# A change to a kernel

A Trainium2 kernel in Tile for eight cores. Each change is traced through the code before it is run; then its result is given, and at the end why.

## The inputs

From the reference program:

~~~python
D_MODEL = 1024
BATCH = 1
SEQ = 512
DEPTH = 2
CHUNK = 64
N_HEADS_M = 4
DH_M = 256
W_M = N_HEADS_M * DH_M
CONV_W = 4
N_HEADS_A = 8
DH_A = 128
W_A = N_HEADS_A * DH_A
N_HEADS_IDX = 8
DH_IDX = 64
IDX_W_SCALE = (N_HEADS_IDX ** -0.5) * (DH_IDX ** -0.5)
TOPK_MAX = 256
Q_BLOCK = 128
D_FF = 2816
ROPE_THETA = 10000.0
EPS = 1e-6
NEG = -1e30
FORGET_BIAS_LO = 3.0
FORGET_BIAS_HI = 6.0
SPLITS = (W_M, W_M, W_M, W_M, N_HEADS_M, N_HEADS_M, W_A, DH_A, DH_A,
          N_HEADS_IDX * DH_IDX, N_HEADS_IDX, DH_IDX, D_MODEL, D_MODEL)
N_IN = sum(SPLITS)
OFF_F = 4 * W_M + N_HEADS_M
kernel_name = 'hybrid_mlstm_dsa_sandwich_block'
_drawn_inputs = setup_float32
def setup_float32(seed: int = 0) -> dict:
    key = jax.random.key(0)
    ks = jax.random.split(key, 16)
    def nrm(k, shape, scale):
        return jax.random.normal(k, shape, jnp.float32) * scale
    def gain(k, shape):
        return 1.0 + 0.05 * jax.random.normal(k, shape, jnp.float32)
    b_in = nrm(ks[6], (DEPTH, N_IN), 0.02)
    b_in = b_in.at[:, OFF_F:OFF_F + N_HEADS_M].add(
        jnp.linspace(FORGET_BIAS_LO, FORGET_BIAS_HI, N_HEADS_M, dtype=jnp.float32))
    return {
        'x': nrm(ks[0], (BATCH, SEQ, D_MODEL), 1.0),
        'norm_mix_pre': gain(ks[1], (DEPTH, D_MODEL)),
        'norm_mix_post': gain(ks[2], (DEPTH, D_MODEL)),
        'norm_ffn_pre': gain(ks[3], (DEPTH, D_MODEL)),
        'norm_ffn_post': gain(ks[4], (DEPTH, D_MODEL)),
        'w_in': nrm(ks[5], (DEPTH, D_MODEL, N_IN), D_MODEL ** -0.5),
        'b_in': b_in,
        'conv_qk': nrm(ks[7], (DEPTH, CONV_W, 2 * W_M), CONV_W ** -0.5),
        'norm_mlstm_head': gain(ks[8], (DEPTH, W_M)),
        'norm_idx_k': gain(ks[9], (DEPTH, DH_IDX)),
        'w_branch_mlstm': nrm(ks[10], (DEPTH, W_M, D_MODEL), W_M ** -0.5),
        'w_branch_attn': nrm(ks[11], (DEPTH, W_A, D_MODEL), W_A ** -0.5),
        'w_out': nrm(ks[12], (DEPTH, D_MODEL, D_MODEL), D_MODEL ** -0.5),
        'w_ffn_gate': nrm(ks[13], (DEPTH, D_MODEL, D_FF), D_MODEL ** -0.5),
        'w_ffn_up': nrm(ks[14], (DEPTH, D_MODEL, D_FF), D_MODEL ** -0.5),
        'w_ffn_down': nrm(ks[15], (DEPTH, D_FF, D_MODEL), D_FF ** -0.5),
    }
def setup_float32(seed=0):
    import zlib
    import numpy as np
    out = dict(_drawn_inputs(seed))
    spreads = {}
    factors = {}
    for name, (base, spread) in spreads.items():
        noise = np.random.default_rng([zlib.crc32(name.encode()), seed]).standard_normal(out[name].shape)
        drawn = base * np.exp(spread * noise) if base else spread * noise
        out[name] = __import__('jax').numpy.asarray(drawn.astype(out[name].dtype))
    for name, factor in factors.items():
        out[name] = (out[name] * factor).astype(out[name].dtype)
    return out
def setup_inputs():
    return {k: jnp.asarray(v).astype(jnp.bfloat16) for k, v in setup_float32(0).items()}
~~~

## The kernel

This version passes the check below. Parts that the changes do not touch are left out, as marked.

~~~python
import contextlib
import math
import numpy as np
import ml_dtypes
import concourse.bass as bass
from concourse import mybir
from concourse.replica_groups import get_cc_xor_peer_info
BF = mybir.dt.bfloat16
F32 = mybir.dt.float32
ALU = mybir.AluOpType
ACTF = mybir.ActivationFunctionType
AX = mybir.AxisListType
G8 = [list(range(8))]
S = 512
DEPTH = 2
EPS = 1e-6
NEG = -1e30
OFF_MQ, OFF_MK, OFF_MV, OFF_MO = 0, 1024, 2048, 3072
OFF_IF = 4096
OFF_AQ = 4104
OFF_AK = 5128
OFF_GM = 5968
KVW = 840
IDX_W_SCALE = (8 ** -0.5) * (64 ** -0.5)
C8 = ("core_a", "core_b", "hbm")
CH = [q * 2 + j for j in range(2) for q in range(4)]
def input_shard_spec():
    return {
        "x": (None, C8, None),
        "w_ffn_gate": (None, None, C8),
        "w_ffn_up": (None, None, C8),
        "w_ffn_down": (None, C8, None),
    }
def _rope_table(dim):
    half = dim // 2
    inv = 10000.0 ** (-np.arange(half, dtype=np.float32) / np.float32(half))
    ang = np.arange(S, dtype=np.float32)[:, None] * inv[None, :].astype(np.float32)
    c, s = np.cos(ang).astype(np.float32), np.sin(ang).astype(np.float32)
    return np.concatenate([c, c], 1), np.concatenate([-s, s], 1)
def kernel(tc, ins, outs):
    nc = tc.nc
# ... lines 42 to 46 left out
    eye = np.eye(128, dtype=np.float32)
    f32_np = np.concatenate([
        eye,
        (p[:, None] % 64 == np.arange(64)[None, :]).astype(np.float32),
        np.where(p[:, None] > p[None, :], 1e30, 0.0).astype(np.float32),
        np.roll(eye, 64, axis=0),
    ], 1).astype(np.float32)
    sels = [
        ((p[:, None] // 64 == kh) & (p[:, None] % 64 == hf * 32 + p[None, :] % 32)).astype(np.float32)
        for hf in range(2) for kh in range(2)
    ]
    bf_np = np.concatenate([
        eye, np.full((128, 128), 1.0 / 1024), np.ones((128, 128)), np.full((128, 128), 1.0 / 256),
# ... lines 60 to 62 left out
    NB = bf_np.shape[1]
# ... lines 64 to 82 left out
    ):
        def psum(name, shape=(128, 512)):
            return pp.tile(list(shape), F32, name=name, tag="acc")
        def psum_t(shape, dt, name):
            return pt.tile(shape, dt, name=name, tag="tr")
        def f32w(name, shape=(128, 512)):
            return tp.tile(list(shape), F32, name=name, tag="f32w", bufs=4)
        tiles_of, dgs_of = {}, {}
        def small(name, shape, dt=F32, bufs=2):
            tiles_of[name] = t_ = tp.tile(list(shape), dt, name=name, tag=name, bufs=bufs)
            return t_
        def act_set(name):
            tc.keep_in_program_order(nc.scalar.preload_act_table_set(name))
        def warm(n, w=384):
            for _ in range(n):
                tc.keep_in_program_order(nc.tensor.matmul(idle[:, 0:w], lhsT=EYE, rhs=bc[:, 0:w], start=True, stop=True))
        EXP_SET = "exp_and_others"
        class InOrder:
            def __init__(self):
                self.last = None
            def __getattr__(self, name):
                def issue(*a, **k):
                    with contextlib.ExitStack() as st:
                        if self.last is not None:
                            st.enter_context(tc.issue_after(self.last))
                        r = getattr(nc.gpsimd, name)(*a, **k)
                    self.last = r.ins
                    return r
                return issue
        pool = InOrder()
        MANUAL = {mybir.EngineType.PE, mybir.EngineType.Activation, mybir.EngineType.DVE}
        LN_SET, SILU_SET = "natural_log_exp_and_others", "silu_and_others"
        def exchange(dst, src, pattern, gather, stream):
            with tc.collective(replica_groups=G8, shared_outs=[dst], sems=1, stream=stream) as cc:
                (recv,) = cc.sems
                kw = dict(repeat=pattern) if gather else dict(rearrange=pattern)
                cc.remote_dma_broadcast_einops(dst, src, remote_sem=recv, **kw)
                cc.wait_inc(recv, 16, acquire=[dst])
        def pair_exchange(dst, src, stream):
            with tc.collective(replica_groups=G8, shared_outs=[dst], sems=1, stream=stream) as cc:
                (recv,) = cc.sems
                for arm in tc.SwitchCoreId([mybir.EngineType.Pool], n=128):
                    peer = get_cc_xor_peer_info(arm.logical, 1, node_id_4=arm.node_id_4)
                    cc.remote_dma(dst, src, remote_sem=recv, pid=peer.peer_pid, routing_id=peer.peer_routing_id, dma_engine_mask=peer.peer_dma_mask)
                cc.wait_inc(recv, 16, acquire=[dst])
        def load(dst, src):
            tc.keep_in_program_order(nc.sync.dma_start(out=dst, in_=src))
        def load_cols(dst, src, step):
            for k in range(0, dst.shape[1], step):
                load(dst[:, k:k + step, :], src[:, k:k + step, :])
        x_in = tp.tile([64, 1024], BF, name="x_in", tag="f32w", bufs=4)
        load(x_in[:], ins["x"][0])
        bc = cp.tile([128, NB], BF, name="bc")
        blk = lambda i: bc[:, i * 128:(i + 1) * 128]
        EYE, ONES1024, ONES, ONES256, HEYE = (blk(i) for i in range(5))
        SEL = [[blk(5), blk(6)], [blk(7), blk(8)]]
        ROLL = blk(9)
        CAT, SAT = bc[:, 1280:1792], bc[:, 1792:2304]
        nc.scalar.dma_start(out=bc[:, 0:384], in_=bf_d[:, 0:384])
        idle = pw.tile([128, 512], F32, name="idle", tag="idle")
        grow = cp.tile([64, 128], BF, name="grow")
        rope = cp.tile([128, 384], F32, name="rope")
        CI, SI, CA, SA = rope[:, 0:64], rope[:, 64:128], rope[:, 128:256], rope[:, 256:384]
        nik_all = cp.tile([64, DEPTH, 64], BF, name="nik_all")
        gpid = nc.gpsimd.partition_id()
        for h in range(2):
            pool.dma_start(out=rope[h * 64:(h + 1) * 64, 0:128], in_=rope_d[bass.ds(gpid * 64, 64), 0:128])
        pool.dma_start(out=nik_all[:], in_=ins["norm_idx_k"][:, :].unsqueeze(0).broadcast_to([64, DEPTH, 64]))
        brow = cp.tile([1, DEPTH, KVW + 8], BF, name="brow")
        nc.scalar.dma_start(out=grow[0:16, :], in_=ins["norm_mix_pre"][:, :].rearrange("l (c p) -> (l c) p", p=128))
        fc = cp.tile([128, 448], F32, name="fc")
        EYEF, SELQ, TRIM, SWAP = fc[:, 0:128], fc[:, 128:192], fc[:, 192:320], fc[:, 320:448]
        NORMS = ("norm_mix_pre", "norm_mix_post", "norm_ffn_pre", "norm_ffn_post")
        def indexer_weights(l):
            wl = ins["w_in"][l].rearrange("(k p) c -> p k c", p=128)
            w_kv = wp.tile([128, 8, KVW + 8], BF, name="w_kv")
            load_cols(w_kv[:, :, 256:KVW], wl[:, :, OFF_AK + 256:OFF_AK + KVW], 1)
            load(w_kv[:, :, KVW:KVW + 8], wl[:, :, OFF_IF:OFF_IF + 8])
            return w_kv
        w_kv0 = indexer_weights(0)
        load(brow[:, :, 0:KVW], ins["b_in"][:, OFF_AK:OFF_AK + KVW].unsqueeze(0))
        load(brow[:, :, KVW:KVW + 8], ins["b_in"][:, OFF_IF:OFF_IF + 8].unsqueeze(0))
        ones_row = bc[0:1, 256:384]
        sel = cp.tile([4, 129], F32, name="sel")
        adm = cp.tile([128, 256], F32, name="adm")
        selb = cp.tile([4, 128], BF, name="selb")
        kcs = cp.tile([64, DEPTH, 128], F32, name="kcs")
        NP = 30
        prow = cp.tile([32, 128], BF, name="prow")
        pcol = cp.tile([128, NP], F32, name="pcol")
        gcol = cp.tile([128, 64], F32, name="gcol")
        PR = {}
        epsc = cp.tile([128, 1], F32, name="epsc")
        nc.vector.memset(epsc[:], EPS)
        l16 = cp.tile([128, 1], F32, name="l16")
        nc.vector.memset(l16[:], math.log(16.0))
        leps = cp.tile([128, 1], F32, name="leps")
        nc.vector.memset(leps[:], math.log(EPS / 2))
        ones4 = cp.tile([4, 1], F32, name="ones4")
        nc.vector.memset(ones4[:], 1.0)
        def key_tables(l_, eng):
            n_ = nik_all[:, l_, :]
            eng.tensor_tensor(out=kcs[:, l_, 0:64], in0=CI[0:64], in1=n_, op=ALU.mult)
            eng.tensor_tensor(out=kcs[:, l_, 64:96], in0=SI[0:64, 0:32], in1=n_[:, 32:64], op=ALU.mult)
            eng.tensor_tensor(out=kcs[:, l_, 96:128], in0=SI[0:64, 32:64], in1=n_[:, 0:32], op=ALU.mult)
        pid = nc.sync.partition_id()
        def more_constants():
            load(fc[:, 0:192], f32_d[:, 0:192])
            load(rope[0:64, 128:384], rope_d[bass.ds(pid * 64, 64), 128:384])
        def late_constants(part):
            if part == 0:
                load(sel[:], sel_d[bass.ds(pid, 1), :, :].rearrange("o a b -> (o a) b"))
                for h in range(2):
                    load(adm[h * 64:(h + 1) * 64, :], adm_d[bass.ds(pid, 1), h, :].broadcast_to([64, 256]))
                return
            if part == 1:
                load(bc[:, 1152:NB], bf_d[:, 1152:NB])
                return
            load(nmh[:], ins["norm_mlstm_head"][:, bass.ds(pid * 128, 128)].rearrange("l p -> p l"))
            load(bc[:, 384:1152], bf_d[:, 384:1152])
            load(fc[:, 192:448], f32_d[:, 192:448])
            for i in range(1, 4):
                load(grow[i * 16:(i + 1) * 16, :], ins[NORMS[i]][:, :].rearrange("l (c p) -> (l c) p", p=128))
        def param_rows():
            b_, c_ = ins["b_in"], ins["conv_qk"]
            col_ = bass.ds(pid * 128, 128)
            for l_ in range(DEPTH):
                for a_, nm in enumerate(("mq", "mk", "mv", "mo")):
                    PR[nm, l_, 0] = l_ * 4 + a_
                PR["aq", l_, 0] = 8 + l_
                for a_, nm in enumerate(("gm", "ga")):
                    PR[nm, l_, 0] = 10 + l_ * 2 + a_
                for j_ in range(4):
                    for a_, nm in enumerate(("cq", "ck")):
                        PR[nm, l_, j_] = 14 + l_ * 8 + j_ * 2 + a_
                load(prow[l_ * 4:l_ * 4 + 4, :], b_[l_, 0:4096].rearrange("(a c) -> a c", c=1024)[:, col_])
                load(prow[10 + l_ * 2:12 + l_ * 2, :], b_[l_, OFF_GM:OFF_GM + 2048].rearrange("(a c) -> a c", c=1024)[:, col_])
            load(prow[14:30, :], c_[:, :, :].rearrange("l j (a c) -> (l j a) c", c=1024)[:, col_])
            load(prow[8:10, :], b_[:, bass.ds(OFF_AQ + pid * 128, 128)])
        def param_cols():
            ppr = psum_t([128, NP], BF, "ppr")
            nc.tensor.transpose(ppr[:], prow[0:NP, :], EYE[0:NP, 0:NP])
            nc.scalar.copy(out=pcol[:], in_=ppr[:])
        nmh = cp.tile([128, DEPTH], BF, name="nmh")
        gcol0 = cp.tile([128, 16], F32, name="gcol0")
        def gain_cols(dst, n, copy=nc.vector.tensor_copy):
            pg_ = psum_t([128, n], BF, "pgc")
            nc.tensor.transpose(pg_[:], grow[0:n, :], EYE[0:n, 0:n])
            copy(out=dst[:].rearrange("p (n j q) -> p n j q", j=2, q=4), in_=pg_[:].rearrange("p (n q j) -> p n j q", j=2, q=4))
        def gain(i, l):
            r = i * 16 + l * 8
            src = gcol0 if i == 0 else gcol
            return src[:, r:r + 8].unsqueeze(2).broadcast_to([128, 8, 32])
        def col(*key):
            return pcol[:, PR[key]:PR[key] + 1]
        xT = [ap.tile([128, 8, 32], F32, name=f"xT{hf}") for hf in range(2)]
        px = psum_t([128, 8, 64], BF, "px")
        for kk in range(8):
            nc.tensor.transpose(px[:, kk, :], x_in[:, CH[kk] * 128:(CH[kk] + 1) * 128], EYE[0:64, 0:64])
        for hf in range(2):
            nc.vector.tensor_copy(out=xT[hf][:], in_=px[:, :, hf * 32:(hf + 1) * 32])
        gain_cols(gcol0, 16)
        warm(5, 256)
        def inv_rms(src, hf):
            sq = small(f"sq{hf}", [128, 8, 32], BF, 1)
            nc.scalar.activation(out=sq[:], in_=src, func=ACTF.Square)
            pr = psum_t([128, 32], F32, "pr")
            for kk in range(8):
                nc.tensor.matmul(pr[:], lhsT=ONES1024, rhs=sq[:, kk, :], start=kk == 0, stop=kk == 7)
            ln = small(f"ln{hf}", [128, 32], F32, 1)
            nc.scalar.activation(out=ln[:], in_=pr[:], func=ACTF.Ln, bias=epsc[:])
            rs = small(f"rs{hf}", [128, 32], F32, 1)
            nc.scalar.activation(out=rs[:], in_=ln[:], func=ACTF.Exp, scale=-0.5)
            return rs[:].unsqueeze(1).broadcast_to([128, 8, 32])
        def norm_chain(zT_fn, hf, g_post, g_pre, dst, keep=False):
            if zT_fn is not None:
                zT = zT_fn()
                yield
                zg = small(f"zg{hf}", [128, 8, 32], F32, 1)
                nc.vector.tensor_tensor(out=zg[:], in0=zT, in1=g_post, op=ALU.mult)
                rs = inv_rms(zT, hf)
                nc.vector.tensor_tensor(out=zg[:], in0=zg[:], in1=rs, op=ALU.mult)
                nc.vector.tensor_tensor(out=xT[hf][:], in0=xT[hf][:], in1=zg[:], op=ALU.add)
                yield
            if g_pre is None:
                return
            xg = small(f"xg{hf}", [128, 8, 32], F32, 1)
            (nc.vector if zT_fn is None else nc.gpsimd).tensor_tensor(out=xg[:], in0=xT[hf][:], in1=g_pre, op=ALU.mult)
            rs = inv_rms(xT[hf][:], hf)
            nc.vector.tensor_tensor(out=dst, in0=xg[:], in1=rs, op=ALU.mult)
            if keep:
                nc.vector.tensor_tensor(out=xg[:], in0=xg[:], in1=rs, op=ALU.mult)
        def interleave(gens, order):
            for i_ in order:
                next(gens[i_], None)
            for g_ in gens:
                for _ in g_:
                    pass
        def rope_apply(dst, src, Ct, St, n, d, P0, P1, name, eng=nc.vector):
            h = d // 2
            a = tp.tile([128, n, d], F32, name=f"ra{name}", tag=f"ra{n}_{d}")
            b = tp.tile([128, n, d], F32, name=f"rb{name}", tag=f"rb{n}_{d}")
            P = P1 - P0
            cb = Ct[P0:P1].unsqueeze(1).broadcast_to([P, n, d])
            eng.tensor_tensor(out=a[P0:P1], in0=src, in1=cb, op=ALU.mult)
            s1 = St[P0:P1, 0:h].unsqueeze(1).broadcast_to([P, n, h])
            s2 = St[P0:P1, h:d].unsqueeze(1).broadcast_to([P, n, h])
            eng.tensor_tensor(out=b[P0:P1, :, 0:h], in0=src[:, :, h:d], in1=s1, op=ALU.mult)
            eng.tensor_tensor(out=b[P0:P1, :, h:d], in0=src[:, :, 0:h], in1=s2, op=ALU.mult)
            eng.tensor_tensor(out=dst, in0=a[P0:P1], in1=b[P0:P1], op=ALU.add)
        hT = ap.tile([128, 8, 64], BF, name="hT")
        hTlo = ap.tile([128, 8, 64], BF, name="hTlo")
        def layer_pre(l, hf, h_all, zT_fn=None, g_post=None):
            hp_ = ap.tile([128, 8, 32], BF, name=f"hp{hf}")
            ts = slice(hf * 32, (hf + 1) * 32)
            yield from norm_chain(zT_fn, hf, g_post, gain(0, l), hp_[:], l == 0)
            exchange(h_all[:, hf], hp_[:], "R p k t -> S p R k t", True, f"h{hf}")
            (nc.scalar.copy if l == 0 else nc.vector.tensor_copy)(out=hT[:, :, ts], in_=hp_[:])
            if l == 0:
                nc.vector.tensor_tensor(out=hTlo[:, :, ts], in0=tiles_of[f"xg{hf}"][:], in1=hp_[:], op=ALU.subtract)
        def gathered(name):
            return ap.tile([128, 2, 8, 8, 32], BF, name=name, tag="h_all")
        act_set(LN_SET)
        h_all = gathered("h_all0")
        interleave([layer_pre(0, hf, h_all) for hf in range(2)], [0, 1])
        for l in range(DEPTH):
            hp = l == 0
            wl = ins["w_in"][l].rearrange("(k p) c -> p k c", p=128)
            w_kv = w_kv0 if l == 0 else indexer_weights(l)
            if l == 0:
                more_constants()
# ... lines 314 to 316 left out
            w_m = wp.tile([128, 8, 512], BF, name="w_m", tag="w_m")
            def load_m(i, o):
                load_cols(w_m[:, :, i * 128:(i + 1) * 128], wl[:, :, bass.ds(o + pid * 128, 128)], 2)
# ... lines 320 to 322 left out
            w_ag = wp.tile([128, 8, 384], BF, name="w_ag", tag="w_ag")
            w_aq, w_g = w_ag[:, :, 0:128], w_ag[:, :, 128:384]
            w_bm, w_ba, w_o = (wp.tile([128, 8, 1024], BF, name=n_) for n_ in ("w_bm", "w_ba", "w_o"))
            def load_square(w_, src):
                for k in range(8):
                    for c in range(2):
                        load(w_[:, k, c * 512:(c + 1) * 512], src[l, k * 128:(k + 1) * 128, c * 512:(c + 1) * 512])
            def load_rest():
                load_cols(w_aq, wl[:, :, bass.ds(OFF_AQ + pid * 128, 128)], 2)
                load_m(1, OFF_MK)
                if l == 0:
                    late_constants(1)
                load_m(2, OFF_MV)
                if l == 0:
                    late_constants(2)
                load_m(3, OFF_MO)
                for i in range(2):
                    load_cols(w_g[:, :, i * 128:(i + 1) * 128], wl[:, :, bass.ds(OFF_GM + i * 1024 + pid * 128, 128)], 2)
            def load_squares():
                load_square(w_ba, ins["w_branch_attn"])
                load_square(w_bm, ins["w_branch_mlstm"])
                load_square(w_o, ins["w_out"])
            def load_ffn():
                w_f2 = wp.tile([128, 8, 704], BF, name="w_f2", tag="w_m")
                w_fg, w_fu = w_f2[:, :, 0:352], w_f2[:, :, 352:704]
                load_cols(w_fg, ins["w_ffn_gate"][l].rearrange("(k p) c -> p k c", p=128), 1)
                load_cols(w_fu, ins["w_ffn_up"][l].rearrange("(k p) c -> p k c", p=128), 1)
                w_fd = wp.tile([128, 3, 1024], BF, name="w_fd", tag="w_ag")
                for kt in range(3):
                    r = 128 if kt < 2 else 96
                    for c in range(2):
                        load(w_fd[:r, kt, c * 512:(c + 1) * 512], ins["w_ffn_down"][l, kt * 128:kt * 128 + r, c * 512:(c + 1) * 512])
                return w_fg, w_fu, w_fd
            if l > 0:
                load_squares()
                load_m(0, OFF_MQ)
                load_rest()
            def own_mm(dst, w, c0, c1, n, idx=False):
                srcs = [hT] + ([hTlo] if (hp and idx) else [])
                for si, src in enumerate(srcs):
                    for kk in range(8):
                        for g, c in enumerate((c0, c1)):
                            nc.tensor.matmul(dst[g * 64:(g + 1) * 64], lhsT=src[:, kk, :], rhs=w[:, CH[kk], c:c + n], start=si == 0 and kk == 0, stop=False)
                for g, c in enumerate((c0, c1)):
                    nc.tensor.matmul(dst[g * 64:(g + 1) * 64], lhsT=ones_row[:, 0:64], rhs=brow[0:1, l, c:c + n], start=False, stop=True)
            def proj(name, w, c0):
                ps_ = psum(name)
                for kk in range(8):
                    nc.tensor.matmul(ps_[:], lhsT=w[:, CH[kk], c0:c0 + 128], rhs=h_all[:, :, :, kk, :], start=kk == 0, stop=kk == 7)
                return ps_[:].rearrange("p (h r t) -> p h r t", h=2, t=32)
            def nat(t_):
                return t_.rearrange("p (r h t) -> p h r t", h=2, t=32)
            qkT = ap.tile([128, 2, 2, 512], BF, name="qkT", tag="qkT")
            pres = {}
            def conv_weights(l_):
                for i in range(2):
                    dg = small(f"dg{i}", [128, 4, 128], BF, 1)
                    for j in range(4):
                        pool.tensor_scalar_mul(out=dg[:, j, :], in0=EYE, scalar1=col(("cq", "ck")[i], l_, j))
                    dgs_of[l_, i] = dg
            def qk_evac(i, pq):
                pre = small("pre", [128, 516], BF)
                nc.gpsimd.memset(pre[:, 0:4], 0.0)
                nc.scalar.activation(out=nat(pre[:, 4:516]), in_=pq, func=ACTF.Identity, bias=col(("mq", "mk")[i], l, 0))
                pres[i] = pre
            def qk_conv(i):
                dg, pre = dgs_of[l, i], pres[i]
                pc = psum("pc")
                for j in range(4):
                    nc.tensor.matmul(pc[:], lhsT=dg[:, j, :], rhs=pre[:, 1 + j:513 + j], start=j == 0, stop=j == 3)
                nc.scalar.activation(out=qkT[:, 0, i, :], in_=pc[:], func=ACTF.Silu)
            manual = contextlib.ExitStack()
            manual.enter_context(tc.manual_schedule(engines=MANUAL))
            if l == 0:
                key_tables(0, pool)
            warm(8, 256) if l == 0 else warm(5)
            pki = psum("pki")
            own_mm(pki[:, 0:80], w_kv, 768, 768, 80, idx=True)
            piq = psum("piq")
            own_mm(piq[:, 0:256], w_kv, 256, 512, 256, idx=True)
            ik = pki[0:64, 8:72]
            fsb = small("fsb", [64, 8])
# ... lines 405 to 409 left out
            rsk = small("rsk", [64, 1])
            nc.scalar.activation(out=rsk[:], in_=mv2[:, 1:2], func=ACTF.Ln, bias=epsc[0:64])
            nc.scalar.activation(out=rsk[:], in_=rsk[:], func=ACTF.Exp, scale=-0.5)
            kia = small("kia", [64, 64], F32, 1)
            kib = small("kib", [64, 64], F32, 1)
# ... lines 415 to 419 left out
            ki4 = tp.tile([64, 4, 64], BF, name="ki4")
# ... lines 421 to 432 left out
            NK = 2 if hp else 1
# ... lines 434 to 436 left out
            kip = tp.tile([128, 2, 64], BF, name="kip")
            nc.scalar.copy(out=kip[:, 0:NK], in_=ptk[:, 0:NK])
            kv_all = ap.tile([128, 4, 8, 64], BF, name="kv_all", tag="kv_all")
# ... lines 440 to 445 left out
            if hp:
                qir = tp.tile([128, 4, 64], F32, name="qir", tag="qir")
                rope_apply(qir[:], piq[:, 0:256].rearrange("p (n d) -> p n d", n=4), CI, SI, 4, 64, 0, 128, "qi")
                qi2 = tp.tile([128, 4, 2, 64], BF, name="qi2")
                nc.vector.tensor_copy(out=qi2[:, :, 0, :], in_=qir[:])
                nc.vector.tensor_tensor(out=qi2[:, :, 1, :], in0=qir[:], in1=qi2[:, :, 0, :], op=ALU.subtract)
            else:
                qi2 = tp.tile([128, 2, 2, 64], BF, name="qi2")
# ... lines 454 to 457 left out
            wsel = tp.tile([128, 4, 64], F32, name="wsel")
# ... lines 459 to 465 left out
            if_all = ap.tile([4, 2, 8, 64], F32, name="if_all", tag="if_all")
            exchange(if_all[:], ifp[:], "R p j t -> S p j R t", True, "if")
            NQ = qi2.shape[1]
            qiT = tp.tile([128, 4, 128], BF, name="qiT")
# ... lines 470 to 484 left out
            def key_value():
                pkv = psum("pkv")
                own_mm(pkv[:, 0:128], w_kv, 0, 128, 128)
                kf = tp.tile([64, 128], F32, name="kf", tag="qir")
                nc.scalar.copy(out=kf[:], in_=pkv[0:64, 0:128])
                kv_tok = tp.tile([128, 128], BF, name="kv_tok")
                nc.scalar.copy(out=kv_tok[64:128, :], in_=pkv[64:128, 0:128])
                rope_apply(kv_tok[0:64, :].unsqueeze(1), kf[:].unsqueeze(1), CA, SA, 1, 128, 0, 64, "k", pool)
                return kv_tok
# ... lines 494 to 497 left out
            rowA = ap.tile([4, 2, 512], F32, name="rowA", tag="zp0")
            rowB = ap.tile([4, 512], F32, name="rowB", tag="rowB")
            rowC = ap.tile([4, 3, 512], BF, name="rowC")
# ... lines 501 to 509 left out
            def head_sum(j):
                for kh in range(2):
                    nc.tensor.matmul(psS[kh * 64:(kh + 1) * 64, 0:256], lhsT=wsel[:, j, :], rhs=rls[j][:, kh * 256:(kh + 1) * 256], start=j == 0, stop=j == 3)
# ... lines 513 to 527 left out
            sc = ap.tile([128, 256], F32, name="sc")
            nc.vector.tensor_tensor(out=sc[:], in0=psS[:, 0:256], in1=adm[:], op=ALU.add)
            wk = ap.tile([128, 256], F32, name="wk")
            top = ap.tile([128, 128], F32, name="top")
# ... lines 532 to 542 left out
            aqb = tp.tile([128, 512], BF, name="aqb", tag="aqb")
# ... lines 544 to 548 left out
            aq1 = tp.tile([128, 512], BF, name="aq1", tag="aq1")
            pool.tensor_tensor(out=aq1[:], in0=aqb[:], in1=CAT, op=ALU.mult)
            aq2 = tp.tile([128, 512], BF, name="aq2")
            nc.scalar.copy(out=aq2[:], in_=prl[:])
            pool.tensor_tensor(out=aq2[:], in0=aq2[:], in1=SAT, op=ALU.mult)
            qa = ap.tile([128, 8, 64], BF, name="qa")
            pool.tensor_tensor(out=qa[:].rearrange("p s t -> p (s t)"), in0=aq1[:], in1=aq2[:], op=ALU.add)
            q_all = ap.tile([128, 8, 64], BF, name="q_all")
# ... lines 557 to 560 left out
            kvp = tp.tile([128, 2, 64], BF, name="kvp")
# ... lines 562 to 568 left out
            Mb = ap.tile([128, 512], F32, name="Mb", tag="Mb")
# ... lines 570 to 579 left out
            Md = ap.tile([128, 4, 128], F32, name="Md", tag="Md")
            pool.tensor_tensor(out=Md[:], in0=Mb[:].rearrange("p (t e) -> p t e", t=4), in1=TRIM.unsqueeze(1).broadcast_to([128, 4, 128]), op=ALU.add)
            pvf = proj("pvf", w_m, 256)
            vf = tp.tile([128, 512], BF, name="vf", tag="vf")
# ... lines 584 to 587 left out
            vt = ap.tile([128, 4, 128], BF, name="vt")
            nc.scalar.copy(out=vt[:], in_=pvt[:])
            sTs, dws = {}, {}
            def ml_decay(st):
                W = 512 - st * 128
                dw = f32w("dw")
                nc.scalar.activation(out=dw[:, 0:128], in_=Md[:, st, :], func=ACTF.Exp, scale=-1.0, bias=acol[:, st:st + 1])
                if W > 128:
                    nc.scalar.activation(out=dw[:, 128:W], in_=Mb[:, st * 128 + 128:512], func=ACTF.Exp, scale=-1.0, bias=acol[:, st:st + 1])
                dws[st] = dw
            def ml_score(st):
                W = 512 - st * 128
                pS = psum("pS")
                for d in range(2):
                    nc.tensor.matmul(pS[:, 0:W], lhsT=qkT[:, d, 1, st * 128:(st + 1) * 128], rhs=qkT[:, d, 0, st * 128:512], start=d == 0, stop=d == 1)
                sb = small("sb", [128, 512], BF)
                nc.scalar.copy(out=sb[:, 0:W], in_=pS[:, 0:W])
                sT = small("sT", [128, 512], BF)
                pool.tensor_tensor(out=sT[:, 0:W], in0=sb[:, 0:W], in1=dws[st][:, 0:W], op=ALU.mult)
                sTs[st] = sT
            acc = {}
            def ml_sum(st):
                W = 512 - st * 128
                if st == 0:
                    acc["n"], acc["d"] = psum("pn"), psum("pd")
                sT = sTs[st]
                nc.tensor.matmul(acc["n"][:, st * 128:512], lhsT=vt[:, st, :], rhs=sT[:, 0:W], start=st == 0, stop=st == 3)
                nc.tensor.matmul(acc["d"][:, st * 128:512], lhsT=ONES, rhs=sT[:, 0:W], start=st == 0, stop=st == 3)
# ... lines 616 to 622 left out
            vA = ap.tile([128, 4, 128], BF, name="vA")
            nc.scalar.copy(out=vA[:], in_=pva[:])
            qh = ap.tile([128, 2, 8, 32], BF, name="qh")
# ... lines 626 to 629 left out
            em2 = ap.tile([128, 512], F32, name="em2", tag="em")
# ... lines 631 to 635 left out
            mm2 = tp.tile([128, 128], F32, name="mm2")
# ... lines 637 to 639 left out
            mb = ap.tile([128, 256], BF, name="mb")
            nc.vector.tensor_scalar(out=mb[:], in0=sc[:], scalar1=thr[:], scalar2=NEG, op0=ALU.is_lt, op1=ALU.mult)
            PT = [ap.tile([128, 4, 2, 128], BF, name=f"PT{hf}") for hf in range(2)]
            haT = [ap.tile([128, 8, 32], BF, name=f"haT{hf}") for hf in range(2)]
            pls, pes = {}, {}
            def attn_logits(hf, hg):
                pl = psum("pl")
                for kh in range(2):
                    c = slice(kh * 256, (kh + 1) * 256)
                    nc.tensor.matmul(pl[:, c], lhsT=qh[:, hf, 4 * hg:4 * hg + 4, :], rhs=kT[:, c], start=True, stop=False)
                    nc.tensor.matmul(pl[:, c], lhsT=SEL[hf][kh], rhs=mb[:], start=False, stop=True)
                pls[hf, hg] = pl
            def attn_exp(hf, hg):
                pl = pls[hf, hg]
                nb = small("nb", [128, 1])
                nc.vector.tensor_reduce(out=nb[:], in_=pl[:], axis=AX.X, op=ALU.max, negate=True)
                pe = small("pe", [128, 512], BF)
                sm = small("sm", [128, 1])
                nc.scalar.activation(out=pe[:], in_=pl[:], func=ACTF.Exp, bias=nb[:], accum_out=sm[:])
                pes[hf, hg] = (pe, sm)
            def attn_scale(hf, hg):
                pe, sm = pes[hf, hg]
                ri = small("ri", [128, 1])
                nc.vector.reciprocal(out=ri[:], in_=sm[:])
                nc.vector.tensor_scalar_mul(out=pe[:], in0=pe[:], scalar1=ri[:])
            def attn_transpose(hf, hg):
                t_ = psum_t([128, 4, 128], BF, "PTp")
                for s_ in range(4):
                    nc.tensor.transpose(t_[:, s_, :], pes[hf, hg][0][:, s_ * 128:(s_ + 1) * 128], EYE)
                nc.vector.tensor_copy(out=PT[hf][:, :, hg, :], in_=t_[:])
            def attn_pv(hf):
                pho = psum("pho")
                for st in range(4):
                    nc.tensor.matmul(pho[:, 0:256], lhsT=vA[:, st, :], rhs=PT[hf][:, st, :, :], start=st == 0, stop=st == 3)
                nc.scalar.copy(out=haT[hf][:].rearrange("p k t -> p (k t)"), in_=pho[:, 0:256])
            gps = {}
            def gate_mm(i, w_, c0, k0, k1):
                if k0 == 0:
                    gps[i] = psum("pg")
                for kk in range(k0, k1):
                    nc.tensor.matmul(gps[i][:], lhsT=w_[:, CH[kk], c0:c0 + 128], rhs=h_all[:, :, :, kk, :], start=kk == 0, stop=kk == 7)
            def gate_src(i):
                return gps[i][:].rearrange("p (h r t) -> p h r t", h=2, t=32)
            gp = ap.tile([128, 8, 2, 64], BF, name="gp")
            def gate_act(i):
                gth = f32w("gth")
                nc.scalar.activation(out=nat(gth[:]), in_=gate_src(i), func=ACTF.Tanh, scale=0.5, bias=bo2[:, 2 + i:3 + i])
                pool.tensor_scalar(out=gp[:, :, i, :], in0=gth[:].rearrange("p (s t) -> p s t", s=8), scalar1=0.5, scalar2=0.5, op0=ALU.mult, op1=ALU.add)
# ... lines 688 to 696 left out
            og = ap.tile([128, 512], F32, name="og")
# ... lines 698 to 714 left out
            un = tp.tile([128, 512], BF, name="un", tag="vf")
            nc.scalar.copy(out=un[:], in_=pn[:])
            up = ap.tile([128, 8, 64], BF, name="up")
# ... lines 718 to 720 left out
            sqn = tp.tile([128, 512], BF, name="sqn", tag="aq1")
# ... lines 722 to 725 left out
            d2 = tp.tile([128, 512], BF, name="d2", tag="aqb")
            nc.vector.tensor_tensor(out=d2[:], in0=p2[:], in1=em2[:], op=ALU.max)
            attn_transpose(1, 1)
            pq2 = psum("pq2")
            nc.tensor.matmul(pq2[:], lhsT=ONES256, rhs=sqn[:], start=True, stop=False)
            nc.tensor.matmul(pq2[:], lhsT=EYE, rhs=d2[:], start=False, stop=True)
            ssp = ap.tile([128, 8, 64], F32, name="ssp", tag="em")
            nc.scalar.copy(out=ssp[:].rearrange("p r t -> p (r t)"), in_=pq2[:])
            ss_all = ap.tile([128, 8, 64], F32, name="ss_all")
            u_all = ap.tile([128, 8, 64], BF, name="u_all")
            with tc.collective(replica_groups=G8, shared_outs=[ss_all[:], u_all[:]], sems=1, stream="u") as cc:
                (recv,) = cc.sems
                cc.remote_dma_broadcast_einops(u_all[:], up[:], remote_sem=recv, rearrange="R p S t -> S p R t")
                cc.remote_dma_broadcast_einops(ss_all[:], ssp[:], remote_sem=recv, rearrange="R p S t -> S p R t")
                cc.wait_inc(recv, 32, acquire=[ss_all[:], u_all[:]])
            attn_pv(1)
            gate_mm(0, w_g, 0, 3, 8)
            gate_act(0)
            gate_mm(1, w_g, 128, 0, 8)
            gate_act(1)
            g_all = ap.tile([128, 8, 2, 64], BF, name="g_all")
            exchange(g_all[:], gp[:], "R p S g t -> S p R g t", False, "g")
            act_set(LN_SET)
            if l == 0:
                gain_cols(gcol, 64, nc.scalar.copy)
            def quarter_mm(name, w_, src):
                pb = psum(name)
                for k in range(8):
                    lhs, row = src(k)
                    for q in range(4):
                        nc.tensor.matmul(pb[q * 32:(q + 1) * 32, 0:256], lhsT=lhs, rhs=w_[:, row, q * 256:(q + 1) * 256], start=k == 0, stop=k == 7, tile_position=(0, q * 32))
                return pb
            def to_features(pb, name):
                br = small("br", [128, 256], BF)
                nc.scalar.copy(out=br[:], in_=pb[:, 0:256])
                tb = psum_t([128, 2, 128], BF, name)
                for j in range(2):
                    nc.tensor.transpose(tb[:, j, :], br[:, j * 128:(j + 1) * 128], EYE)
                return tb[:].rearrange("p j (q t) -> p (j q) t", q=4)
            gv = g_all[:].rearrange("p (q j) g t -> p g j q t", j=2)
            yT = [ap.tile([128, 8, 32], BF, name=f"yT{hf}") for hf in range(2)]
            pbs = {}
            def branch_mm(hf, bi):
                ts = slice(hf * 32, (hf + 1) * 32)
                if bi == 0:
                    pbs[hf, bi] = quarter_mm("pb", w_bm, lambda k: (um[:, k // 2, k % 2, ts], k))
                else:
                    pbs[hf, bi] = quarter_mm("pb", w_ba, lambda k: (haT[hf][:, k, :], k))
            def branch_gate(hf, bi, first):
                ts = slice(hf * 32, (hf + 1) * 32)
                tv = to_features(pbs[hf, bi], "tb").rearrange("p (j q) t -> p j q t", j=2)
                yv = yT[hf][:].rearrange("p (j q) t -> p j q t", j=2)
                if first:
                    nc.vector.tensor_tensor(out=yv, in0=tv, in1=gv[:, bi, :, :, ts], op=ALU.mult)
                else:
                    y2 = small("y2", [128, 2, 4, 32], BF)
                    nc.vector.tensor_tensor(out=y2[:], in0=tv, in1=gv[:, bi, :, :, ts], op=ALU.mult)
                    nc.vector.tensor_tensor(out=yv, in0=yv, in1=y2[:], op=ALU.add)
            f_all = gathered("f_all")
            def mixer_out(hf):
                def zT():
                    pz = quarter_mm("pz", w_o, lambda k: (yT[hf][:, k, :], CH[k]))
                    return to_features(pz, "tz")
                fp = ap.tile([128, 8, 32], BF, name=f"fp{hf}")
                yield from norm_chain(zT, hf, gain(1, l), gain(2, l), fp[:])
                exchange(f_all[:, hf], fp[:], "R p k t -> S p R k t", True, f"f{hf}")
            branch_mm(0, 1)
            branch_mm(1, 1)
            sv = ss_all[:].rearrange("p (h e) t -> p h e t", e=2)
            tot = tp.tile([128, 4, 64], F32, name="tot")
            nc.vector.tensor_tensor(out=tot[:], in0=sv[:, :, 0, :], in1=sv[:, :, 1, :], op=ALU.add)
            nc.scalar.activation(out=tot[:], in_=tot[:], func=ACTF.Ln)
            rsm = tp.tile([128, 4, 64], F32, name="rsm")
            nc.scalar.activation(out=rsm[:], in_=tot[:], func=ACTF.Exp, scale=-0.5)
            um = ap.tile([128, 4, 2, 64], BF, name="um")
            nc.vector.tensor_tensor(out=um[:], in0=u_all[:].rearrange("p (h e) t -> p h e t", e=2), in1=rsm[:].unsqueeze(2).broadcast_to([128, 4, 2, 64]), op=ALU.mult)
            branch_mm(0, 0)
            branch_gate(0, 1, True)
            branch_mm(1, 0)
            branch_gate(0, 0, False)
            branch_gate(1, 1, True)
            branch_gate(1, 0, False)
            manual.close()
            w_fg, w_fu, w_fd = load_ffn()
            interleave([mixer_out(0), mixer_out(1)], [0, 0, 1, 0, 1, 1])
            act_set(SILU_SET)
            warm(6)
            gT = [ap.tile([128, 3, 256], BF, name=f"gT{hf}", tag=("Mb", "Md")[hf]) for hf in range(2)]
            def ffn_up(hf):
                for ft in range(3):
                    r = 128 if ft < 2 else 96
                    pgf = psum("pgf")
                    puf = psum("puf")
                    for (pd_, w_) in ((pgf, w_fg), (puf, w_fu)):
                        for kk in range(8):
                            nc.tensor.matmul(pd_[:r, 0:256], lhsT=w_[:, CH[kk], ft * 128:ft * 128 + r], rhs=f_all[:, hf, :, kk, :], start=kk == 0, stop=kk == 7)
                    sg = f32w("sg", (128, 256))
                    nc.scalar.activation(out=sg[:r], in_=pgf[:r, 0:256], func=ACTF.Silu)
                    nc.vector.tensor_tensor(out=gT[hf][:r, ft, :], in0=sg[:r], in1=puf[:r, 0:256], op=ALU.mult)
            z_alls = [ap.tile([128, 8, 8, 32], BF, name=f"z_all{hf}", tag=("qkT" if hf == 0 else "kv_all")) for hf in range(2)]
            def ffn_down(hf):
                zp = ap.tile([128, 8, 8, 32], BF, name=f"zp{hf}", tag=f"zp{hf}")
                for kp in range(4):
                    pdn = psum("pdn")
                    for i in range(2):
                        kk = 2 * kp + i
                        for kt in range(3):
                            r = 128 if kt < 2 else 96
                            nc.tensor.matmul(pdn[:, i * 256:(i + 1) * 256], lhsT=w_fd[:r, kt, CH[kk] * 128:(CH[kk] + 1) * 128], rhs=gT[hf][:r, kt, :], start=kt == 0, stop=kt == 2)
                    dst = zp[:].rearrange("p s k t -> p k s t")[:, 2 * kp:2 * kp + 2]
                    src = pdn[:].rearrange("p (k s t) -> p k s t", k=2, t=32)
                    if kp % 2:
                        nc.vector.tensor_copy(out=dst, in_=src)
                    else:
                        nc.scalar.copy(out=dst, in_=src)
                exchange(z_alls[hf][:], zp[:], "R p S k t -> S p R k t", False, f"z{hf}")
            def ffn_zT(hf):
                warm(2 + hf)
                pz2 = psum("pz2")
                for r in range(8):
                    nc.tensor.matmul(pz2[:, 0:256], lhsT=HEYE, rhs=z_alls[hf][:, r, :, :], start=r == 0, stop=r == 7)
                return pz2[:, 0:256].rearrange("p (k t) -> p k t", t=32)
            if l + 1 < DEPTH:
                conv_weights(l + 1)
            ffn_up(0)
            ffn_up(1)
            act_set(LN_SET)
            ffn_down(0)
            ffn_down(1)
            if l + 1 < DEPTH:
                h_all = gathered("h_all1")
                interleave([layer_pre(l + 1, hf, h_all, lambda hf=hf: ffn_zT(hf), gain(3, l)) for hf in range(2)], [0, 0, 1, 0, 1, 1])
            else:
                ov = out[0].rearrange("(r h t) (q f) -> h q t r f", r=8, h=2, q=4)
                for hf in range(2):
                    for _ in norm_chain(lambda: ffn_zT(hf), hf, gain(3, l), None, None):
                        pass
                    xb = small(f"xb{hf}", [128, 8, 32], BF, 1)
                    nc.vector.tensor_copy(out=xb[:], in_=xT[hf][:])
                    po_ = psum_t([128, 2, 128], BF, "pxo")
                    for j in range(2):
                        nc.tensor.transpose(po_[:, j, :], xb[:, j * 4:(j + 1) * 4, :], EYE)
                    xo = small(f"xo{hf}", [128, 256], BF, 1)
                    nc.vector.tensor_copy(out=xo[:], in_=po_[:].rearrange("p j f -> p (j f)"))
                    x_all = ap.tile([128, 8, 256], BF, name=f"x_all{hf}", tag=f"zp{hf}")
                    exchange(x_all[:], xo[:], "R p f -> S p R f", True, f"x{hf}")
                    for q in range(4):
                        eng = nc.sync if q % 2 == 0 else nc.scalar
                        eng.dma_start(out=ov[hf, q], in_=x_all[q * 32:(q + 1) * 32, :, :])
~~~

## The check

Each version is built for the chip and then run in the instruction-level simulator with its race detector on. The run must end, and the outputs must be finite and agree with the reference within bounds. A version can fail by a data race, a semaphore race, a deadlock, NaN or inf, wrong values, a read of memory that it has not written, or a refusal by the build. The simulator fills memory that was never written with NaN and refuses most reads of bytes that still belong to an earlier tile. Tile gives a tile its slot at its first write; tiles of one tag take their slots in the order in which the code first writes them, while other ready work may be reordered; a deadlock over slots is found when the kernel is built. The race detector takes semaphore waits and drains, with what follows from them, as order. Queue order serves between TensorE's matmuls and transposes, except in the row-tile case below; on another engine it does not order a compute instruction's write after an earlier compute instruction's read, whatever the distance. It also counts as data races, when nothing orders them, two engines on one PSUM bank and 32-partition quadrant, reads included; two matmuls from different row tiles of one tiling mode into one bank and quadrant; and two Pool instructions in which different Q7 cores both read or both write the same 16 partitions, the cores being counted from each operand's start partition. A wait on an engine's compute instruction covers its earlier compute instructions. Most reads of SBUF or PSUM bytes last written under another tensor's name are refused, padding included.

## Change 1, to the kernel above

~~~diff
--- before.py
+++ after.py
@@ -50,6 +50,7 @@
         (p[:, None] % 64 == np.arange(64)[None, :]).astype(np.float32),
         np.where(p[:, None] > p[None, :], 1e30, 0.0).astype(np.float32),
         np.roll(eye, 64, axis=0),
+        (p[:, None] % 32 == p[None, :] % 32) / 1024,
     ], 1).astype(np.float32)
     sels = [
         ((p[:, None] // 64 == kh) & (p[:, None] % 64 == hf * 32 + p[None, :] % 32)).astype(np.float32)
@@ -111,7 +112,7 @@
                 return issue
         pool = InOrder()
         MANUAL = {mybir.EngineType.PE, mybir.EngineType.Activation, mybir.EngineType.DVE}
-        LN_SET, SILU_SET = "natural_log_exp_and_others", "silu_and_others"
+        LN_SET, RSQ_SET, SILU_SET = "natural_log_exp_and_others", "abs_reciprocal_sqrt_and_small", "silu_and_others"
         def exchange(dst, src, pattern, gather, stream):
             with tc.collective(replica_groups=G8, shared_outs=[dst], sems=1, stream=stream) as cc:
                 (recv,) = cc.sems
@@ -150,7 +151,9 @@
         pool.dma_start(out=nik_all[:], in_=ins["norm_idx_k"][:, :].unsqueeze(0).broadcast_to([64, DEPTH, 64]))
         brow = cp.tile([1, DEPTH, KVW + 8], BF, name="brow")
         nc.scalar.dma_start(out=grow[0:16, :], in_=ins["norm_mix_pre"][:, :].rearrange("l (c p) -> (l c) p", p=128))
-        fc = cp.tile([128, 448], F32, name="fc")
+        fc = cp.tile([128, 576], F32, name="fc")
+        gpost = cp.tile([128, DEPTH, 256], BF, name="gpost")
+        TOKQ = fc[:, 448:576]
         EYEF, SELQ, TRIM, SWAP = fc[:, 0:128], fc[:, 128:192], fc[:, 192:320], fc[:, 320:448]
         NORMS = ("norm_mix_pre", "norm_mix_post", "norm_ffn_pre", "norm_ffn_post")
         def indexer_weights(l):
@@ -200,7 +203,9 @@
                 return
             load(nmh[:], ins["norm_mlstm_head"][:, bass.ds(pid * 128, 128)].rearrange("l p -> p l"))
             load(bc[:, 384:1152], bf_d[:, 384:1152])
-            load(fc[:, 192:448], f32_d[:, 192:448])
+            load(fc[:, 192:576], f32_d[:, 192:576])
+            for q in range(4):
+                load(gpost[q * 32:(q + 1) * 32], ins["norm_mix_post"][:, q * 256:(q + 1) * 256].unsqueeze(0).broadcast_to([32, DEPTH, 256]))
             for i in range(1, 4):
                 load(grow[i * 16:(i + 1) * 16, :], ins[NORMS[i]][:, :].rearrange("l (c p) -> (l c) p", p=128))
         def param_rows():
@@ -249,12 +254,10 @@
             pr = psum_t([128, 32], F32, "pr")
             for kk in range(8):
                 nc.tensor.matmul(pr[:], lhsT=ONES1024, rhs=sq[:, kk, :], start=kk == 0, stop=kk == 7)
-            ln = small(f"ln{hf}", [128, 32], F32, 1)
-            nc.scalar.activation(out=ln[:], in_=pr[:], func=ACTF.Ln, bias=epsc[:])
             rs = small(f"rs{hf}", [128, 32], F32, 1)
-            nc.scalar.activation(out=rs[:], in_=ln[:], func=ACTF.Exp, scale=-0.5)
+            nc.scalar.activation(out=rs[:], in_=pr[:], func=ACTF.Abs_reciprocal_sqrt, bias=epsc[:])
             return rs[:].unsqueeze(1).broadcast_to([128, 8, 32])
-        def norm_chain(zT_fn, hf, g_post, g_pre, dst, keep=False):
+        def norm_chain(zT_fn, hf, g_post, g_pre, dst, keep=False, eng=None):
             if zT_fn is not None:
                 zT = zT_fn()
                 yield
@@ -267,7 +270,7 @@
             if g_pre is None:
                 return
             xg = small(f"xg{hf}", [128, 8, 32], F32, 1)
-            (nc.vector if zT_fn is None else nc.gpsimd).tensor_tensor(out=xg[:], in0=xT[hf][:], in1=g_pre, op=ALU.mult)
+            (eng or (nc.vector if zT_fn is None else nc.gpsimd)).tensor_tensor(out=xg[:], in0=xT[hf][:], in1=g_pre, op=ALU.mult)
             rs = inv_rms(xT[hf][:], hf)
             nc.vector.tensor_tensor(out=dst, in0=xg[:], in1=rs, op=ALU.mult)
             if keep:
@@ -302,7 +305,7 @@
                 nc.vector.tensor_tensor(out=hTlo[:, :, ts], in0=tiles_of[f"xg{hf}"][:], in1=hp_[:], op=ALU.subtract)
         def gathered(name):
             return ap.tile([128, 2, 8, 8, 32], BF, name=name, tag="h_all")
-        act_set(LN_SET)
+        act_set(RSQ_SET)
         h_all = gathered("h_all0")
         interleave([layer_pre(0, hf, h_all) for hf in range(2)], [0, 1])
         for l in range(DEPTH):
@@ -391,6 +394,7 @@
                 for j in range(4):
                     nc.tensor.matmul(pc[:], lhsT=dg[:, j, :], rhs=pre[:, 1 + j:513 + j], start=j == 0, stop=j == 3)
                 nc.scalar.activation(out=qkT[:, 0, i, :], in_=pc[:], func=ACTF.Silu)
+            act_set(LN_SET)
             manual = contextlib.ExitStack()
             manual.enter_context(tc.manual_schedule(engines=MANUAL))
             if l == 0:
@@ -745,7 +749,7 @@
             gate_act(1)
             g_all = ap.tile([128, 8, 2, 64], BF, name="g_all")
             exchange(g_all[:], gp[:], "R p S g t -> S p R g t", False, "g")
-            act_set(LN_SET)
+            act_set(RSQ_SET)
             if l == 0:
                 gain_cols(gcol, 64, nc.scalar.copy)
             def quarter_mm(name, w_, src):
@@ -768,7 +772,7 @@
             def branch_mm(hf, bi):
                 ts = slice(hf * 32, (hf + 1) * 32)
                 if bi == 0:
-                    pbs[hf, bi] = quarter_mm("pb", w_bm, lambda k: (um[:, k // 2, k % 2, ts], k))
+                    pbs[hf, bi] = quarter_mm("pb", w_bm, lambda k: (um[hf][:, k // 2, k % 2, :], k))
                 else:
                     pbs[hf, bi] = quarter_mm("pb", w_ba, lambda k: (haT[hf][:, k, :], k))
             def branch_gate(hf, bi, first):
@@ -783,22 +787,34 @@
                     nc.vector.tensor_tensor(out=yv, in0=yv, in1=y2[:], op=ALU.add)
             f_all = gathered("f_all")
             def mixer_out(hf):
-                def zT():
-                    pz = quarter_mm("pz", w_o, lambda k: (yT[hf][:, k, :], CH[k]))
-                    return to_features(pz, "tz")
+                pz = quarter_mm("pz", w_o, lambda k: (yT[hf][:, k, :], CH[k]))
+                yield
+                br = small("br", [128, 256], BF)
+                ssq = small("ssq", [128, 1])
+                nc.scalar.activation(out=br[:], in_=pz[:, 0:256], func=ACTF.Square, accum_out=ssq[:])
+                ptq = psum_t([128, 1], F32, "ptq")
+                nc.tensor.matmul(ptq[:], lhsT=TOKQ, rhs=ssq[:], start=True, stop=True)
+                rst = small("rst", [128, 1])
+                nc.scalar.activation(out=rst[:], in_=ptq[:], func=ACTF.Abs_reciprocal_sqrt, bias=epsc[:])
+                nc.vector.scalar_tensor_tensor(out=br[:], in0=pz[:, 0:256], scalar=rst[:], in1=gpost[:, l, :], op0=ALU.mult, op1=ALU.mult)
+                tz = psum_t([128, 2, 128], BF, "tz")
+                for j in range(2):
+                    nc.tensor.transpose(tz[:, j, :], br[:, j * 128:(j + 1) * 128], EYE)
+                nc.vector.tensor_tensor(out=xT[hf][:], in0=xT[hf][:], in1=tz[:].rearrange("p j (q t) -> p (j q) t", q=4), op=ALU.add)
+                yield
                 fp = ap.tile([128, 8, 32], BF, name=f"fp{hf}")
-                yield from norm_chain(zT, hf, gain(1, l), gain(2, l), fp[:])
+                yield from norm_chain(None, hf, None, gain(2, l), fp[:], eng=nc.gpsimd)
                 exchange(f_all[:, hf], fp[:], "R p k t -> S p R k t", True, f"f{hf}")
             branch_mm(0, 1)
             branch_mm(1, 1)
             sv = ss_all[:].rearrange("p (h e) t -> p h e t", e=2)
             tot = tp.tile([128, 4, 64], F32, name="tot")
             nc.vector.tensor_tensor(out=tot[:], in0=sv[:, :, 0, :], in1=sv[:, :, 1, :], op=ALU.add)
-            nc.scalar.activation(out=tot[:], in_=tot[:], func=ACTF.Ln)
-            rsm = tp.tile([128, 4, 64], F32, name="rsm")
-            nc.scalar.activation(out=rsm[:], in_=tot[:], func=ACTF.Exp, scale=-0.5)
-            um = ap.tile([128, 4, 2, 64], BF, name="um")
-            nc.vector.tensor_tensor(out=um[:], in0=u_all[:].rearrange("p (h e) t -> p h e t", e=2), in1=rsm[:].unsqueeze(2).broadcast_to([128, 4, 2, 64]), op=ALU.mult)
+            nc.scalar.activation(out=tot[:], in_=tot[:], func=ACTF.Abs_reciprocal_sqrt)
+            um = [ap.tile([128, 4, 2, 32], BF, name=f"um{hf}") for hf in range(2)]
+            for hf in range(2):
+                ts = slice(hf * 32, (hf + 1) * 32)
+                nc.vector.tensor_tensor(out=um[hf][:], in0=u_all[:].rearrange("p (h e) t -> p h e t", e=2)[:, :, :, ts], in1=tot[:, :, ts].unsqueeze(2).broadcast_to([128, 4, 2, 32]), op=ALU.mult)
             branch_mm(0, 0)
             branch_gate(0, 1, True)
             branch_mm(1, 0)
@@ -807,7 +823,7 @@
             branch_gate(1, 0, False)
             manual.close()
             w_fg, w_fu, w_fd = load_ffn()
-            interleave([mixer_out(0), mixer_out(1)], [0, 0, 1, 0, 1, 1])
+            interleave([mixer_out(0), mixer_out(1)], [0, 1, 0, 1, 0, 1])
             act_set(SILU_SET)
             warm(6)
             gT = [ap.tile([128, 3, 256], BF, name=f"gT{hf}", tag=("Mb", "Md")[hf]) for hf in range(2)]
@@ -849,7 +865,7 @@
                 conv_weights(l + 1)
             ffn_up(0)
             ffn_up(1)
-            act_set(LN_SET)
+            act_set(RSQ_SET)
             ffn_down(0)
             ffn_down(1)
             if l + 1 < DEPTH:
@@ -860,12 +876,12 @@
                 for hf in range(2):
                     for _ in norm_chain(lambda: ffn_zT(hf), hf, gain(3, l), None, None):
                         pass
-                    xb = small(f"xb{hf}", [128, 8, 32], BF, 1)
+                    xb = tp.tile([128, 8, 32], BF, name=f"xb{hf}", tag=f"sq{hf}")
                     nc.vector.tensor_copy(out=xb[:], in_=xT[hf][:])
                     po_ = psum_t([128, 2, 128], BF, "pxo")
                     for j in range(2):
                         nc.tensor.transpose(po_[:, j, :], xb[:, j * 4:(j + 1) * 4, :], EYE)
-                    xo = small(f"xo{hf}", [128, 256], BF, 1)
+                    xo = small("br", [128, 256], BF)
                     nc.vector.tensor_copy(out=xo[:], in_=po_[:].rearrange("p j f -> p (j f)"))
                     x_all = ap.tile([128, 8, 256], BF, name=f"x_all{hf}", tag=f"zp{hf}")
                     exchange(x_all[:], xo[:], "R p f -> S p R f", True, f"x{hf}")
~~~

### Trace

1. Hunks in diff order.
 - `f32_np`: 128 more columns, 1/1024 where p%32 agrees.
 - `RSQ_SET`: a new table-set name.
 - `fc`: 448 to 576 columns; `gpost` [128, 2, 256] BF; `TOKQ` = columns 448:576.
 - `late_constants(2)`: wider `fc` load, four `gpost` loads.
 - `inv_rms`: Ln and Exp become one `Abs_reciprocal_sqrt`; tags `ln0`, `ln1` go.
 - `norm_chain`: `eng` argument.
 - `act_set`: RSQ before layer 0, LN before each manual region, RSQ after the gates and before `ffn_down`.
 - `branch_mm`, `um`: one tile becomes two; `rsm` goes.
 - `mixer_out`: token-major normalisation; tags `br`, `ssq`, `rst`, PSUM tiles `ptq`, `tz`; new interleave order.
 - Output: `xb` takes tag `sq{hf}`, `xo` takes tag `br`.

2. Constant block. The original columns are 128 + 64 + 128 + 128 = 448, so the new block occupies 448:576, which is `TOKQ`. Dividing a boolean array gives float64; the final `.astype(np.float32)` converts it, and 1/1024 is exact. The declaration of `f32_d` is left out, so whether its width follows `f32_np` is unseen. The two `fc` loads, 0:192 and 192:576, cover all 576 columns with no hole.

3. `gpost` bytes. For q=0, partitions 0..31 receive columns 0:256 for both layers; for q=1, 32..63 receive 256:512; for q=3, 96..127 receive 768:1024. Each source is [2, 256], unsqueezed and broadcast to [32, 2, 256], equal to the destination. All 128 partitions are written under the name `gpost`. The call of `load_rest` for layer 0 is left out, but `nmh` and `fc[:, 192:448]` come from the same branch and must already be loaded there.

4. `inv_rms` arithmetic. Before: exp(-0.5·ln(m+eps)) = (m+eps)^-0.5. After: `Abs_reciprocal_sqrt` of `pr` plus `epsc`, the same value since m+eps > 0. Input is PSUM F32, output SBUF F32, bias a [128,1] pointer. The Trainium skill warns about the accuracy of `Rsqrt` and `Reciprocal`; it does not say anything about this function, nor name its set. Could a slightly different rounding move the top-k selection? In layer 0 one token's whole column is scaled by one factor, so a small relative error moves every score of that query together and each key only slightly, and `kia` is normalised again afterwards through `rsk`. The exposure remains but is small.

5. Table sets. Activations after `act_set(RSQ_SET)` at the top are Square, the new function and copies; the skill says the cheap functions sit in every set. `rsk` needs Ln and Exp, and `act_set(LN_SET)` now stands just ahead of the manual region in each of the two trips. After `gate_act(1)` come copies, the new function on `tot`, and `mixer_out` with Square and the new function: no Ln or Exp is left. After `ffn_up(1)` come copies and `inv_rms`. If the scheduler moved an activation past a preload, the skill says a compiler pass puts a load before any activation that needs one, so that costs time only.

6. `tot`. `sv` sums two halves; the function runs in place on SBUF F32, giving tot^-0.5, formerly Ln then Exp(-0.5). The read-after-write through DVE, ACT, DVE lies on tracked tiles. For hf=0, `um[0]` takes `u_all` [128,4,2,0:32] times `tot[:, :, 0:32]` broadcast to [128,4,2,32]; for hf=1 it takes 32:64. `branch_mm` k=0 reads `um[hf][:, 0, 0, :]`, k=7 reads `[:, 3, 1, :]`, both [128,32]. Is `um` used before assignment? `branch_mm(0, 1)` and `(1, 1)` take the `else` arm; `branch_mm(0, 0)` comes after the tiles are written.

7. `mixer_out` layout. `quarter_mm` writes `pb[q*32:(q+1)*32, 0:256]` with lhsT [128,32], so partition q·32+t holds token t, features q·256..+255. `gpost` in step 3 has that layout. `ssq` is a sum over 256 features per partition. `TOKQ` is symmetric, and the matmul sums the four partitions with equal p%32 and divides by 1024: the mean over all 1024 features, on all four quarters. K=128, output [128,1] F32, both operands F32 in SBUF: legal for TensorE.

8. Transpose. `tz[:, j, :]` has feature j·128+p of quarter q at column q·32+t. The view `(j q) t` gives index j·4+q for chunk 2q+j, which is `CH[j*4+q]` = q·2+j. `xT` was filled from `CH[kk]`, so the residual add lines up. The old path multiplied by `gain(1, l)` and `rs`; both factors are now inside `br`, so none is lost or doubled.

9. `scalar_tensor_tensor`: in0 is `pz` in PSUM, in1 is `gpost` in SBUF, and the scalar is an SBUF pointer. One PSUM tensor input meets the rule of one per VectorE instruction, and there are not two SBUF tensor inputs, so the quadrant hang does not arise. Does `br` written by Square and then by DVE race? DVE needs `rst`, which needs `ptq`, which needs `ssq` from that same Square. The same chain puts the two engines' reads of the `pz` bank in order.

10. Order and slots. The generator has two yields, so three `next` calls run: `pz`; normalise and add; `fp` and exchange. [0,1,0,1,0,1] gives pz0, pz1, then ptq0, tz0, ptq1, tz1, then pr0, pr1. Two `acc` tiles are live, fewer than the three `pb` tiles held together earlier. Each `tr` tile is read without needing a later `tr` tile: ptq0's reader is the ACT `rst`, tz0's is the DVE add, so no slot cycle forms even with one slot. `br` has two slots: br0's last reader is its transpose, as is br1's. `norm_chain(None, ...)` contains no executed yield and finishes in the third call; its `xg` multiply runs on `nc.gpsimd` with SBUF operands only, start partition 0. Exchanges stay f0 then f1 on every core.

11. Output. `xb` is 512 B, as `sq{hf}` is; `sq` is last read by the ones matmul in `inv_rms`, and `xb` waits for its release. It passes no `bufs` where `small` passed 1; the default of `tp` is in left-out lines, while `kf` reuses tag `qir` in that way. `xo` is [128,256] BF, the shape of `br`; hf=0 and hf=1 take separate slots, and the exchange reads each one's own tile.

12. Space. Added: 512 + 1024 B and four tiny columns. Removed per single buffer: `ln` 256, `rsm` 1024, old `xb` 1024, old `xo` 1024; `um` stays at 1024. Growth is negative, so no sum is needed.

13. Weighing. No printed line shows a fault. The riskiest new access is the DVE read of `pz` after ACT's read of the same bank, closed by `scalar=rst[:]`. The residual doubt sits with the table function and set name, the unseen `f32_d` declaration and the default buffer count. The forecast is a pass.

Verdict before the run: it passes the check (chance of passing: 84 in 100).

### Result

The version passed the check.

## Why change 1 passed

A near version produced NaN or inf:

~~~text
concourse.bass_interp.WorkerFailure: Worker process crashed during simulation: 1 (exit code 1), 2 (exit code 1), 3 (exit code 1), 4 (exit code 1), 5 (exit code 1), 6 (exit code 1), 7 (exit code 1), 8 (exit code 1)
Worker 1 raised bass_rust.NonfiniteError: pgc_1102 has 2048 nan elements, 25%
(The other workers' errors are in this exception's `raised`, and on stderr.)
~~~

From that version to this one:

~~~diff
--- before.py
+++ after.py
@@ -207,5 +207,5 @@
             for q in range(4):
                 load(gpost[q * 32:(q + 1) * 32], ins["norm_mix_post"][:, q * 256:(q + 1) * 256].unsqueeze(0).broadcast_to([32, DEPTH, 256]))
-            for i in range(2, 4):
+            for i in range(1, 4):
                 load(grow[i * 16:(i + 1) * 16, :], ins[NORMS[i]][:, :].rearrange("l (c p) -> (l c) p", p=128))
         def param_rows():
~~~

The change most easily breaks in what it leaves unused. `mixer_out` now multiplies by `gpost[:, l, :]`, so `gain(1, l)` has no reader and the `norm_mix_post` rows of `grow` look dead. They are not. Under `if l == 0`, `gain_cols(gcol, 64, nc.scalar.copy)` still transposes `grow[0:64, :]` whole into `pg_`. Rows 0:16 come from the early `nc.scalar.dma_start`; `for i in range(1, 4)` loads 16:32, 32:48 and 48:64, so every row read has been written.

The near version used `range(2, 4)`, which leaves rows 16:32 unwritten. Each row becomes one column of the [128, 64] tile, so 16 × 128 = 2048 of 8192 elements are NaN. That is exactly the message's "pgc_1102 has 2048 nan elements, 25%". The count pins the cause. The deciding rule is the check's: never-written memory holds NaN. That the columns built from these rows are no longer used does not matter, since the transpose moves them into `pg_` and `nc.scalar.copy` reads that tile whole.

The new arithmetic also holds. `scalar=rst[:]` places the DVE read of `pz` after ACT's Square through `ssq` and `ptq`. `TOKQ` sums the four quarters of each token and divides by 1024.

The trace in hindsight. Steps 7 to 9 carry the forecast: quarter layout, chunk order, and the chain Square, `ssq`, `ptq`, `rst` before the DVE read. The omission is in step 8: it notes that the old `gain(1, l)` factor moved into `br`, but does not ask who still reads `grow` rows 16:32. `gain_cols` does, and `range(1, 4)` fills them. Step 3 rested on the left-out layer-0 call of `load_rest`, step 2 on the unseen `f32_d` width, and step 11 on the unseen default buffer count. The pass settles these for the simulator, along with the build accepting the table-set name and the accuracy being within bounds. It settles nothing about the new function's accuracy on a chip (not run).

To carry over. When a change removes the last use of part of a packed table, check whether a whole-tile read such as a transpose still covers those rows before treating their load as dead, and confirm that the load remains.
